# A change to a kernel

A Trainium2 kernel in Tile. Each change is traced through the code before it is run; then its result is given, and at the end why.

## The inputs

From the reference program:

~~~python
D_MODEL = 1024
BATCH = 1
SEQ = 256
DEPTH = 1
PLE_DIM = 256
EPS = 1e-6
SSD_HEADS = 16
SSD_HEAD_DIM = 64
SSD_INNER = SSD_HEADS * SSD_HEAD_DIM
SSD_GROUPS = 2
SSD_STATE = 64
SSD_CONV = 4
SSD_CHUNK = 128
SSD_CONV_CH = SSD_INNER + 2 * SSD_GROUPS * SSD_STATE
ATT_HEADS = 16
ATT_HEAD_DIM = 64
ATT_INNER = ATT_HEADS * ATT_HEAD_DIM
MOBA_BLOCK = 256
MOBA_TOPK = 3
MOBA_QCHUNK = 16
ROPE_THETA = 10000.0
IN_SPLITS = (SSD_INNER, SSD_CONV_CH, SSD_HEADS, ATT_INNER, ATT_INNER, ATT_INNER, D_MODEL, D_MODEL)
IN_WIDTH = 7440
N_GROUPS = 4
EXPERTS_PER_GROUP = 8
TOPK_IN_GROUP = 2
D_EXPERT = 256
kernel_name = "hybrid_ssd_moba_hiermoe_block"
~~~

The reference program's inputs, by name, type and shape:

~~~text
x: float32 [1, 256, 1024]
p: float32 [1, 1, 256, 256]
positions: int32 [1, 256]
attn_norm_w: float32 [1, 1024]
w_in: float32 [1, 1024, 7440]
conv_w: float32 [1, 4, 1280]
conv_b: float32 [1, 1280]
dt_bias: float32 [1, 16]
a_log: float32 [1, 16]
d_skip: float32 [1, 16]
ssd_norm_w: float32 [1, 1024]
w_ssd_out: float32 [1, 1024, 1024]
w_attn_out: float32 [1, 1024, 1024]
w_out: float32 [1, 1024, 1024]
moe_norm_w: float32 [1, 1024]
w_router_group: float32 [1, 1024, 4]
b_router_group: float32 [1, 4]
w_router_expert: float32 [1, 1024, 32]
b_router_expert: float32 [1, 32]
w_exp_gate: float32 [1, 4, 8, 1024, 256]
w_exp_up: float32 [1, 4, 8, 1024, 256]
w_exp_down: float32 [1, 4, 8, 256, 1024]
ple_norm_w: float32 [1, 1024]
w_ple: float32 [1, 256, 1024]
w_ple_gate: float32 [1, 1024, 1024]
final_norm_w: float32 [1024]
~~~

## The kernel

This version passes the check below. Parts that the changes do not touch are left out, as marked.

~~~python
from collections import deque
import numpy as np
import concourse.bass as bass
import concourse.tile as tile
from concourse import mybir
from concourse.bass import ds
F32 = mybir.dt.float32
F32R = mybir.dt.float32r
BF16 = mybir.dt.bfloat16
I32 = mybir.dt.int32
U32 = mybir.dt.uint32
AF = mybir.ActivationFunctionType
OP = mybir.AluOpType
AX = mybir.AxisListType
ET = mybir.EngineType
PSUM = bass.MemoryType.PSUM
DRAM = bass.MemoryType.DRAM
P = 128
D = 1024
S = 256
NT = S // P
NK = D // P
NE = 32
CAP = 32
PREFETCH = {117: 2, 133: 4, 149: 2, 153: 2, 161: 2, 165: 2}
SPLIT_AHEAD = 2
SPLIT_UNTIL = 28
LOAD_AHEAD = 4
LOAD_UNTIL = 24
NPRE = 16
FIRST = 1
NF1 = (3, 0)
NT1 = (5, 0)
SPLIT_FIRST = 60
PLE_AT = 84
NRING = 19
NROUND = S // CAP
MAXOV = 16
EPS = 1e-6
NPAGE = 23
NQUART = 6
BIG = -1.0e30
MAGIC = 12582912.0
IN_CHUNKS = (
    [("t0", 2304, 464), ("bc", 2048, 256), ("x0", 1024, 512), ("x1", 1536, 512)]
    + [(f"t{i}", 2304 + 464 + 448 * (i - 1), 448) for i in range(1, 6)]
    + [("t6", 5008, 384)]
    + [("z0", 0, 512), ("z1", 512, 512)]
    + [("gs0", 5392, 512), ("gs1", 5904, 512), ("ga0", 6416, 512), ("ga1", 6928, 512)]
)
CST = {}
_o = 0
for _n, _w in (("ident", 128), ("tris", 128), ("ones", 128), ("slot1", 32), ("io32", 32), ("gid", 32), ("io16", 16),
               ("eid", 1), ("r32", 8)):
    CST[_n] = (_o, _w)
    _o += _w
CSTW = _o
CSA = {}
_o = 0
# ... lines 60 to 62 left out
CSAW = _o
PAR = {}
# ... lines 65 to 69 left out
PARW = _o
# ... lines 71 to 83 left out
def split_row_blocks(w, cols):
    out = []
    for c0, cw in cols:
        for h in range(2):
            out.append(w[h * 512:(h + 1) * 512, c0:c0 + cw].reshape(4, P, cw).transpose(1, 0, 2).reshape(-1))
    return np.concatenate(out)
def feature_cols(v):
    return v.reshape(-1, P).T
def lay_out(a):
# ... lines 93 to 96 left out
    def put(n, v):
        m, d = (CST, c) if n in CST else (CSA, ca)
        d[:, m[n][0]:m[n][0] + m[n][1]] = v
    put("ident", np.eye(P))
    put("triu", i[:, None] <= i[None, :])
    put("tris", i[:, None] < i[None, :])
# ... lines 103 to 109 left out
    put("eid", i[:, None])
    put("r32", CAP * np.arange(1, 9))
    f = lambda n: np.asarray(a[n])[0]
    par = np.concatenate([
# ... lines 114 to 124 left out
    return {
# ... lines 126 to 132 left out
        "anw": f("attn_norm_w")[None],
        "fnw": np.asarray(a["final_norm_w"])[None],
        "wr": wr.reshape(P, NK, 36),
        "w_in": split_row_blocks(f("w_in"), [(c0, cw) for _, c0, cw in IN_CHUNKS]),
# ... lines 137 to 145 left out
def build(tc, nc, A, out):
    from contextlib import ExitStack
    with ExitStack() as ctx:
        ctx.enter_context(tc.manual_schedule(engines={ET.SP}))
        emit(ctx, tc, nc, A, out)
def emit(ctx, tc, nc, A, out):
    V, SC, PE, G, SP = nc.vector, nc.scalar, nc.tensor, nc.gpsimd, nc.sync
    kp = ctx.enter_context(tc.tile_pool(name="keep", bufs=1))
    sm = ctx.enter_context(tc.tile_pool(name="small", bufs=2))
    pgp = ctx.enter_context(tc.tile_pool(name="pages", bufs=NPAGE))
    qp = ctx.enter_context(tc.tile_pool(name="quarter", bufs=NQUART))
    psp = ctx.enter_context(tc.tile_pool(name="psum", bufs=1, space=PSUM))
    drp = ctx.enter_context(tc.tile_pool(name="dram", bufs=1, space=DRAM))
    def pg(shape, name, dt=F32):
        return pgp.tile([P] + shape, dt, tag="pg", name=name)
    def qt(shape, name, dt=F32):
        return qp.tile([P] + shape, dt, tag="qt", name=name)
    def acc(name, n=2):
        return [psp.tile([P, 512], F32, tag="acc", name=f"{name}_{i}", bufs=4) for i in range(n)]
    def ps1(shape, name, parts=P, dt=F32):
        return psp.tile([parts] + shape, dt, tag="s", name=name, bufs=2)
    def ps2(shape, name, parts=P, dt=F32):
        return psp.tile([parts] + shape, dt, tag="pt", name=name, bufs=1)
    def ps3(shape, name, parts=P):
        return psp.tile([parts] + shape, F32, tag="o", name=name, bufs=1)
    mm = lambda o, l, r, start, stop: PE.matmul(o, l, r, start=start, stop=stop, skip_group_check=True)
    def mmh(o, l, r, start, stop):
        with tc.high_priority(offset=FIRST):
            mm(o, l, r, start, stop)
    def late(f):
        return lambda *a, **k: tc.keep_in_program_order(f(*a, **k))
    cst = kp.tile([P, CSTW], F32, name="cst")
    par = kp.tile([P, PARW], F32, name="par")
    C = lambda n: cst[:, CST[n][0]:CST[n][0] + CST[n][1]]
    R = lambda n: par[:, PAR[n][0]:PAR[n][0] + PAR[n][1]]
    x_sb = pg([NT, D], "x_sb")
    early = pg([2048], "early")
    E_ = lambda n: early[:, CSA[n][0]:CSA[n][0] + CSA[n][1]]
    eo = [CSAW]
    def et(shape, parts=P):
        n = int(np.prod(shape))
        a = early[0:parts, eo[0]:eo[0] + n]
        eo[0] += n
        assert eo[0] <= 2048
        if len(shape) == 1:
            return a
        names = "abcd"[:len(shape)]
        return a.rearrange(f"p ({' '.join(names)}) -> p {' '.join(names)}", **dict(zip(names, shape)))
    xn = pg([NT, D], "xn")
    anb = pg([D], "anb")
    spread = lambda n: bass.AP(tensor=A[n].tensor, offset=A[n].offset, ap=[[0, P], [1, D]])
    SP.dma_start(x_sb[:, 0, :], A["x"][0:P, :])
    SP.dma_start(anb, spread("anw"))
    SP.dma_start(cst, A["cst"])
    SP.dma_start(par, A["par"])
    ident = C("ident")
    blocks = []
    off = 0
    for n, c0, cw in IN_CHUNKS:
        for h in range(2):
            blocks.append((n, h, "w_in", off, cw))
            off += P * 4 * cw
    for src in ("w_so", "w_ao"):
        for c in range(2):
            for h in range(2):
                blocks.append((f"{src}{c}", h, src, (c * 2 + h) * P * 2048, 512))
    for h in range(2):
        for c in range(2):
            blocks.append((f"w_o{c}", h, "w_o", (c * 2 + h) * P * 2048, 512))
    raws, his, los = {}, {}, {}
    def w_load(b):
        n, h, src, off, cw = blocks[b]
        t = pg([4, cw], f"wr{b}")
        raws[b] = t
        tf = t.rearrange("p k c -> p (k c)")
        for o, n in ((0, 2 * cw), (2 * cw, 2 * cw)) if b == 0 else ((0, 4 * cw),):
            SP.dma_start(tf[:, o:o + n], bass.AP(tensor=A[src].tensor, offset=A[src].offset + off + o,
                                                 ap=[[4 * cw, P], [1, n]]))
            if b == 0 and o == 0:
                SP.dma_start(x_sb[:, 1, :], A["x"][P:2 * P, :])
    def split(hi, lo, raw, pieces, scales=None):
        n = raw.shape[1]
        if scales is not None:
            for i in range(n):
                sc = scales[:, i:i + 1]
# ... lines 231 to 238 left out
    def w_split(b):
        cw = blocks[b][4]
        his[b], los[b] = pg([4, cw], f"wh{b}", F32R), pg([4, cw], f"wl{b}", F32R)
        with tc.high_priority(offset=SPLIT_FIRST if b > 2 else 1):
            split(his[b], los[b], raws.pop(b), 4 if b < 2 else 2)
    w_load(0)
    w_load(1)
    pos_i = kp.tile([P, NT], I32, name="pos_i")
    SP.dma_start(pos_i, A["pos"])
    rank_c = kp.tile([P, 2 * P], BF16, name="rank_c")
    SP.dma_start(rank_c, A["rank_c"])
    SP.dma_start(early[:, 0:CSAW], A["csa"])
    mhalf = kp.tile([P, 4], F32, name="mhalf")
    G.memset(mhalf, -0.5)
    def rms_inv(ss, n, scale, eps, name, E=V):
        v = sm.tile([P, n], F32, name="v" + name, tag="rv")
        r = sm.tile([P, n], F32, name="r" + name, tag="rr")
        E.tensor_scalar(v, ss, scale, eps, op0=OP.mult, op1=OP.add)
        G.tensor_tensor(r, v, mhalf[:, 0:n], op=OP.pow)
        return r
# ... lines 259 to 261 left out
    def norm_factor(t):
        ss = sm.tile([P, 1], F32, name=f"ss{t}", tag="ss")
        if t:
            for j in range(2):
                s = slice(512 * j, 512 * j + 512)
                G.tensor_tensor(xn[:, t, s], x_sb[:, t, s], anb[:, s], op=OP.mult)
        SC.activation(sq1 if t else xn[:, t, :], x_sb[:, t, :], AF.Square, accum_out=ss)
        inv1[t] = rms_inv(ss, 1, 1.0 / D, EPS, f"a{t}", G if t else V)
    def norm_transpose(t):
        ts_ = slice(t * P, (t + 1) * P)
        for j in range(2):
            s = slice(512 * j, 512 * j + 512)
            if t:
                SC.activation(xn[:, t, s], xn[:, t, s], AF.Copy, scale=inv1[t])
            else:
                V.scalar_tensor_tensor(xn[:, t, s], x_sb[:, t, s], inv1[t], anb[:, s], op0=OP.mult, op1=OP.mult)
        for j in range(2):
            pt = ps1([4, P], f"hTp{t}{j}")
            for k4 in range(4):
                k = 4 * j + k4
                PE.transpose(pt[:, k4, :], xn[:, t, k * P:(k + 1) * P], ident)
            ks = slice(4 * j, 4 * j + 4)
            SC.copy(hT_hi[:, ks, ts_], pt)
            V.tensor_tensor(hT_lo[:, ks, ts_], pt, hT_hi[:, ks, ts_].bitcast(F32), op=OP.subtract)
    start = tc.manual_schedule(engines={ET.PE, ET.Activation, ET.DVE})
    start.__enter__()
    norm_factor(0)
    norm_transpose(0)
    cwh = et([50])
    CW = lambda tap, f: cwh[:, tap * 10 + f:tap * 10 + f + 1]
    CB = lambda f: cwh[:, 40 + f:41 + f]
    trig = {}
    def emit_trig():
        W = NT * 32
# ... lines 296 to 301 left out
        posf = sm.tile([P, NT], F32, name="posf", tag="posf")
# ... lines 303 to 307 left out
        V.tensor_tensor(a12[:, 1], ang, a1, op=OP.subtract)
        for c, part in enumerate(two_over_pi_parts()):
            V.tensor_scalar(pr[:, c], a12.rearrange("p a w -> p (a w)"), part, None, op0=OP.mult)
        V.tensor_scalar(rd, pr, MAGIC, MAGIC, op0=OP.add, op1=OP.subtract)
        V.tensor_tensor(pr, pr, rd, op=OP.subtract)
        V.tensor_reduce(fr, pr.rearrange("p c (a w) -> p w (c a)", a=2), axis=AX.X, op=OP.add)
        for i, sh in enumerate((0.25, 0.0)):
            V.tensor_scalar(q[:, i], fr, sh, None, op0=OP.add)
        V.tensor_scalar(r2, q, MAGIC, MAGIC, op0=OP.add, op1=OP.subtract)
        V.tensor_tensor(q, q, r2, op=OP.subtract)
        V.tensor_scalar(q, q, 0.4999999, -0.4999999, op0=OP.min, op1=OP.max)
        cs = et([NT, 64])
        sn = et([NT, 64])
        for i, dst in enumerate((cs, sn)):
            SC.activation(dst[:, :, 32:64], q[:, i].rearrange("p (t f) -> p t f", t=NT), AF.Sin, scale=2.0 * np.pi)
        V.tensor_copy(cs[:, :, 0:32], cs[:, :, 32:64])
        V.tensor_scalar(sn[:, :, 0:32], sn[:, :, 32:64], -1.0, None, op0=OP.mult)
        trig["cs"], trig["sn"] = cs, sn
    T = {}
    def fm_chunk(b0, nf, rhs_hi, rhs_lo, name):
        ps = [t.rearrange("p (f s) -> p f s", f=2) for t in acc(name, nf // 2)]
        for h in range(2):
            ensure(b0 + h)
            hi, lo = his[b0 + h], los[b0 + h]
            for k4 in range(4):
                k = 4 * h + k4
                for f in range(nf):
                    fs = slice(f * P, (f + 1) * P)
                    st = k == 0 and f % 2 == 0
                    o = ps[f // 2][:, f % 2, :]
                    mmh(o, hi[:, k4, fs], rhs_hi[:, k, :], st, False)
                    mmh(o, hi[:, k4, fs], rhs_lo[:, k, :], False, False)
                    mmh(o, lo[:, k4, fs], rhs_hi[:, k, :], False, k == NK - 1)
                yield
            his.pop(b0 + h), los.pop(b0 + h)
        T[name] = ps
    def tm_chunk(b0, cw, name):
        ps = acc(name)
        order = [(h, t) for h in range(2) for t in range(NT)]
        for h, t in sorted(order, key=lambda a: a[1]) if b0 == 0 else order:
            ensure(b0 + h, 0 if b0 == 0 and t == 0 else None)
            hi, lo = his[b0 + h], los[b0 + h]
            for k4 in range(4):
                k = 4 * h + k4
                ts_ = slice(t * P, (t + 1) * P)
                o = ps[t][:, 0:cw]
                mmh(o, hT_hi[:, k, ts_], hi[:, k4, :], k == 0, False)
                mmh(o, hT_hi[:, k, ts_], lo[:, k4, :], False, False)
                mmh(o, hT_lo[:, k, ts_], hi[:, k4, :], False, k == NK - 1)
                if k4 % 2:
                    yield
                if b0 == 0 and (k, t) == NF1:
                    norm_factor(1)
                if b0 == 0 and (k, t) == NT1:
                    norm_transpose(1)
            if t == NT - 1:
# ... lines 364 to 366 left out
    def ensure(b, ahead=None):
        if ahead is None:
            ahead = SPLIT_AHEAD if b < SPLIT_UNTIL else 1
        while splitted[0] <= min(b + ahead, len(blocks) - 1):
            while loaded[0] <= min(splitted[0] + (LOAD_AHEAD if b < LOAD_UNTIL else 1), len(blocks) - 1):
                w_load(loaded[0])
                loaded[0] += 1
            w_split(splitted[0])
            splitted[0] += 1
    def conv_silu(ps, raw, u, f0, nf, name):
        for i in range(nf // 2):
            SC.copy(raw[:, 2 * i:2 * i + 2], ps[i])
        for f in range(nf):
            SC.activation(u[:, f, :], ps[f // 2][:, f % 2, :], AF.Identity, scale=CW(3, f0 + f), bias=CB(f0 + f))
        for f in range(nf):
            for d in (1, 2, 3):
                V.scalar_tensor_tensor(u[:, f, d:S], raw[:, f, 0:S - d], CW(3 - d, f0 + f), u[:, f, d:S],
                                       op0=OP.mult, op1=OP.add)
        SC.activation(raw, u, AF.Tanh)
        V.scalar_tensor_tensor(u, raw, 1.0, u, op0=OP.add, op1=OP.mult)
    def ev_bc():
        ssd_s = pg([4, 512], "ssd_s")
        T["ssd_s"] = ssd_s
        raw = ssd_s[:, 0].rearrange("p (f s) -> p f s", f=2)
        T["bc"] = ssd_s[:, 1].rearrange("p (f s) -> p f s", f=2)
        conv_silu(T.pop("ps_bc"), raw, T["bc"], 8, 2, "bc")
    def ev_x(c):
        if c == 0:
            T["xraw"] = pg([NK, S], "xraw")
            T["xs"] = pg([NK, S], "xsT")
        s = slice(4 * c, 4 * c + 4)
        conv_silu(T.pop(f"ps_x{c}"), T["xraw"][:, s], T["xs"][:, s], 4 * c, 4, f"x{c}")
        if c == 1:
            T.pop("xraw")
# ... lines 401 to 418 left out
    def ev_z(c):
        ps = T.pop(f"ps_z{c}")
        if c == 0:
            T["gz"] = pg([NK, S], "gz")
        for i in range(2):
            g = T["gz"][:, 4 * c + 2 * i:4 * c + 2 * i + 2]
            SC.activation(g, ps[i], AF.Tanh, scale=0.5)
            V.scalar_tensor_tensor(g, g, 1.0, ps[i], op0=OP.add, op1=OP.mult)
    def ev_g(n, c):
        ps = T.pop(f"ps_{n}{c}")
        if c == 0:
            T["t" + n] = pg([NK, S], "t" + n)
        for i in range(2):
            SC.activation(T["t" + n][:, 4 * c + 2 * i:4 * c + 2 * i + 2], ps[i], AF.Tanh, scale=0.5)
# ... lines 433 to 438 left out
        SC.activation(u, ab, AF.Exp, scale=-1.0)
        V.tensor_scalar(d, u, 2.0, None, op0=OP.add)
        V.reciprocal(d, d)
        V.tensor_tensor(s, u, d, op=OP.mult)
        V.tensor_tensor(z, s, s, op=OP.mult)
# ... lines 444 to 446 left out
        V.scalar_tensor_tensor(q, q, 2.0, s, op0=OP.add, op1=OP.mult)
# ... lines 448 to 454 left out
    def ssd():
# ... lines 456 to 473 left out
        scr = drp.tile([16, NT, P], F32, name="scr")
        SP.dma_start(scr, acT)
        LT = []
# ... lines 477 to 497 left out
        for c in range(NT):
            for j in range(2):
                px = ps1([4, P], f"xtok{c}{j}")
                for f in range(4):
                    PE.transpose(px[:, f, :], xs[:, 4 * j + f, c * P:(c + 1) * P], ident)
                V.tensor_tensor(Xdt[:, c, 512 * j:512 * j + 512].rearrange("p (h d) -> p h d", d=64),
                                px.rearrange("p f (a d) -> p (f a) d", d=64),
                                dt[:, c, 8 * j:8 * j + 8, None].to_broadcast([P, 8, 64]), op=OP.mult)
                yield
        XC = pg([NT, D], "XC")
# ... lines 508 to 551 left out
    def ssd_norm():
        y, gz = T.pop("xs"), T.pop("gz")
        pss = ps2([2, NT, 64], "ssq")
        for g in range(2):
            s = slice(4 * g, 4 * g + 4)
            V.tensor_tensor(y[:, s], y[:, s], gz[:, s], op=OP.mult)
            SC.activation(gz[:, s], y[:, s], AF.Square)
            sr = qt([S], f"sr{g}")
            V.tensor_reduce(sr, gz[:, s].rearrange("p f t -> p t f"), axis=AX.X, op=OP.add)
            yield
            for t in range(NT):
                mm(pss[:, g, t, :], sr[:, t * P:(t + 1) * P], C("ones")[:, 0:64], True, True)
        sc_ = sm.tile([P, 4], F32, name="ssqc", bufs=1)
        V.tensor_copy(sc_.rearrange("p (g t) -> p g t", g=2), pss[:, :, :, 0])
        inv = rms_inv(sc_, 4, 1.0 / 512, 4 * EPS, "ssd")
        for _ in range(3):
            yield
        pib = ps1([4, P], "invb")
        for j in range(4):
            PE.transpose(pib[:, j, :], inv[:, j:j + 1].to_broadcast([P, P]), ident)
        hi, lo = pg([NK, S], "yn_hi", F32R), pg([NK, S], "yn_lo", F32R)
        for f in range(NK):
# ... lines 574 to 582 left out
    def rope(w):
        src = T.pop(w)
        dst = pg([NK, S], f"rT{w}")
        for t in range(NT):
            xv = src[:, t, :].rearrange("p (h d) -> p h d", d=64)
            tt = pg([2, 16, 64], f"ro{w}{t}")
            t1, t2 = tt[:, 0], tt[:, 1]
# ... lines 590 to 597 left out
            for j in range(2):
                pt = ps2([4, P], f"rt{w}{t}{j}")
                for f in range(4):
                    PE.transpose(pt[:, f, :], t1f[:, (4 * j + f) * P:(4 * j + f + 1) * P], ident)
                SC.copy(dst[:, 4 * j:4 * j + 4, t * P:(t + 1) * P], pt)
                yield
        T[f"r{w}"] = dst
    cm0 = E_("cmask")
    cm1 = early[:, CSA["zero"][0]:CSA["zero"][0] + 256]
    def attention():
        qT, kT, v = T.pop("r0"), T.pop("r1"), T.pop(2)
        OT_hi, OT_lo = pg([NK, S], "OT_hi", F32R), pg([NK, S], "OT_lo", F32R)
        H = 16
        pexp, ptT, po = {}, {}, {}
        def scores(h):
            f, b = h // 2, slice(64 * (h % 2), 64 * (h % 2) + 64)
# ... lines 614 to 616 left out
            m = sm.tile([P, 2], F32, name=f"m{h}", tag="m", bufs=3)
            sm_ = qt([3 * P], f"sm{h}")
            V.tensor_tensor_reduce(out=sm_[:, 0:P], in0=s[:, 0:P], in1=cm0, scale=1.0, scalar=-3.0e38, op0=OP.add, op1=OP.max, accum_out=m[:, 0:1])
            V.tensor_tensor_reduce(out=sm_[:, P:], in0=s[:, P:], in1=cm1, scale=1.0, scalar=-3.0e38, op0=OP.add, op1=OP.max, accum_out=m[:, 1:2])
            nm = sm.tile([P, 2], F32, name=f"nm{h}", tag="nm", bufs=3)
            V.tensor_scalar(nm, m, -0.125, None, op0=OP.mult)
            e = qt([3 * P], f"e{h}")
            su = sm.tile([P, 2], F32, name=f"su{h}", tag="su", bufs=3)
            SC.activation(e[:, 0:P], sm_[:, 0:P], AF.Exp, scale=0.125, bias=nm[:, 0:1], accum_out=su[:, 0:1])
            SC.activation(e[:, P:], sm_[:, P:], AF.Exp, scale=0.125, bias=nm[:, 1:2], accum_out=su[:, 1:2])
            V.reciprocal(su, su)
            V.tensor_scalar(e[:, 0:P], e[:, 0:P], su[:, 0:1], None, op0=OP.mult)
            V.tensor_scalar(e[:, P:], e[:, P:], su[:, 1:2], None, op0=OP.mult)
            pexp[h] = e
        def trans(h):
            e = pexp.pop(h)
            pt = ps2([3, P], f"eT{h}")
            for j in range(3):
                PE.transpose(pt[:, j, :], e[:, j * P:(j + 1) * P], ident)
            t = qt([3, P], f"eTs{h}")
            (SC.copy if h % 2 else V.tensor_copy)(t, pt)
            ptT[h] = t
        def pv(f):
            o = ps3([S], f"o{f}")
            for j in range(2):
                for hh in range(2):
                    h = 2 * f + hh
                    t = ptT[h].rearrange("p a b -> p (a b)")
                    r = (0, S) if j == 0 else (S, 3 * P)
                    mm(o[64 * hh:64 * hh + 64, j * P:S], v[:, j, 64 * h:64 * h + 64], t[:, r[0]:r[1]], j == 0, j == 1)
            for hh in range(2):
                ptT.pop(2 * f + hh)
            SC.copy(OT_hi[:, f, :], o)
            V.tensor_tensor(OT_lo[:, f, :], o, OT_hi[:, f, :].bitcast(F32), op=OP.subtract)
        for h in range(H + 3):
# ... lines 652 to 654 left out
            if 0 <= h - 1 < H:
                trans(h - 1)
                yield
            if h >= 3 and h % 2:
                pv((h - 3) // 2)
                yield
        T["OT_hi"], T["OT_lo"] = OT_hi, OT_lo
    EW = {}
    nload = [0]
    def expert_load():
        i = nload[0]
        if i >= 3 * NE:
            return
        nload[0] += 1
        q, r = divmod(i, 12)
        e, w = 4 * q + r % 4, "gud"[r // 4]
        if w == "d":
            t = pg([2, D], f"wd{e}")
            SP.dma_start(t, A["w_d"][e].rearrange("(p c) d -> p c d", c=2))
        else:
            t = pg([NK, 256], f"w{w}{e}")
            SP.dma_start(t, A["w_" + w][e].rearrange("(p k) f -> p k f", k=NK))
        EW[w, e] = t
    sides = deque()
    def step(n=1):
        for _ in range(n):
            while sides:
                try:
                    next(sides[0])
                    break
                except StopIteration:
                    sides.popleft()
    step_no = [0]
    PRE = PREFETCH
    def run(gen, rate=1):
        for _ in gen:
            step(rate)
            step_no[0] += 1
            for _ in range(PRE.get(step_no[0], 0)):
                expert_load()
    b = 0
    T["dtv"] = kp.tile([P, NT, 16], F32, name="dtv")
    for n, c0, cw in IN_CHUNKS:
        if n[0] == "t":
            run(tm_chunk(b, cw, "ps_" + n))
            if n == "t0":
                xn = anb = None
                start.__exit__(None, None, None)
        else:
            run(fm_chunk(b, cw // P, hT_hi, hT_lo, "ps_" + n))
        b += 2
# ... lines 706 to 723 left out
        elif n[0] == "z":
            ev_z(int(n[1]))
            if n == "z1":
                sides.appendleft(ssd_norm())
        else:
            ev_g(n[:2], int(n[2]))
    hT_hi = hT_lo = None
    for c in range(2):
        run(fm_chunk(b, 4, T["yn_hi"], T["yn_lo"], f"ps_so{c}"))
        b += 2
        for i, ps in enumerate(T.pop(f"ps_so{c}")):
            o = T["tgs"][:, 4 * c + 2 * i:4 * c + 2 * i + 2]
            V.scalar_tensor_tensor(o, o, 1.0, ps, op0=OP.add, op1=OP.mult)
# ... lines 737 to 740 left out
    for c in range(2):
        run(fm_chunk(b, 4, T["OT_hi"], T["OT_lo"], f"ps_ao{c}"))
        b += 2
        ta, ts_ = T["tga"], T["tgs"]
        for i, ps in enumerate(T.pop(f"ps_ao{c}")):
            s = slice(4 * c + 2 * i, 4 * c + 2 * i + 2)
            V.scalar_tensor_tensor(ta[:, s], ta[:, s], 1.0, ps, op0=OP.add, op1=OP.mult)
# ... lines 748 to 750 left out
    for n in ("tga", "tgs", "OT_hi", "OT_lo"):
        T.pop(n)
    wrw = qt([NK, 64], "wrw")
    G.memset(wrw, 0.0)
    SP.dma_start(wrw[:, :, 0:36], A["wr"])
# ... lines 756 to 758 left out
    def out_proj():
        for h, c, t in [(h, c, t) for h in range(2) for c in range(2) for t in range(NT)]:
            bb = b + 2 * h + c
            ensure(bb)
            hi, lo = his[bb], los[bb]
            for k4 in range(4):
                k = 4 * h + k4
                o = pso(t, c)
                ts_ = slice(t * P, (t + 1) * P)
                mm(o, mT_hi[:, k, ts_], hi[:, k4, :], k == 0, False)
                mm(o, mT_hi[:, k, ts_], lo[:, k4, :], False, False)
                mm(o, mT_lo[:, k, ts_], hi[:, k4, :], False, k == NK - 1)
                if k4 % 2:
                    yield
            if t == NT - 1:
# ... lines 774 to 777 left out
    lg = kp.tile([P, NT, 40], F32, name="lg")
    G.memset(lg[:, :, 4:8], BIG)
    mk = kp.tile([P, NT, NE], BF16, name="mk")
    comb = kp.tile([P, NT, NE], F32, name="comb")
    rk1 = kp.tile([P, NT, NE], F32, name="rk1")
    fac = kp.tile([P, NT, 2], F32, name="fac")
    xmT = pg([NK, S], "xmT")
    xm_hi, xm_lo = pg([NT, D], "xm_hi", F32R), pg([NT, D], "xm_lo", F32R)
    def tn(shape, name, dt=F32):
        return sm.tile([P] + shape, dt, name=name, tag=name.rstrip("01"), bufs=2)
    later, plgs, invm = [], [], []
    for t in range(NT):
        ts_ = slice(t * P, (t + 1) * P)
        ssm = tn([2], f"ssm{t}")
        plg = (ps2 if t else ps3)([64], f"plg{t}")
        for c in range(2):
            s = slice(512 * c, 512 * c + 512)
            V.scalar_tensor_tensor(x_sb[:, t, s], pso(t, c), 0.5, x_sb[:, t, s], op0=OP.mult, op1=OP.add)
            SC.activation(pso(t, c), x_sb[:, t, s], AF.Square, accum_out=ssm[:, c:c + 1])
            SC.copy(xm_hi[:, t, s], x_sb[:, t, s])
            V.tensor_tensor(xm_lo[:, t, s], x_sb[:, t, s], xm_hi[:, t, s].bitcast(F32), op=OP.subtract)
        for j in range(2):
            pt = ps1([4, P], f"xmT{t}{j}")
            for k4 in range(4):
                PE.transpose(pt[:, k4, :], x_sb[:, t, 4 * j + k4::NK], ident)
            (SC.copy if j else V.tensor_copy)(xmT[:, 4 * j:4 * j + 4, ts_], pt)
        for k in range(NK):
            mm(plg, xmT[:, k, ts_], wrw[:, k, :], k == 0, k == NK - 1)
# ... lines 806 to 811 left out
    for t in range(NT):
        plg, inv = plgs[t], invm[t]
        V.scalar_tensor_tensor(lg[:, t, 0:4], plg[:, 0:4], inv, R("br")[:, 0:4], op0=OP.mult, op1=OP.add)
        V.scalar_tensor_tensor(lg[:, t, 8:40], plg[:, 4:36], inv, R("br")[:, 4:36], op0=OP.mult, op1=OP.add)
        g8, gi = tn([8], f"g8{t}"), tn([8], f"gi{t}", U32)
        V.max(g8, lg[:, t, 0:8])
# ... lines 818 to 826 left out
        V.scalar_tensor_tensor(mk[:, t, :], C("io32"), ei[:, 1:2], oh1, op0=OP.is_equal, op1=OP.add)
        prk = (ps2 if t else ps3)([NE], f"prk{t}")
        if t:
            mm(prk, onesb, mk[:, 0, :], True, False)
        mm(prk, trisb, mk[:, t, :], t == 0, True)
        V.scalar_tensor_tensor(rk1[:, t, :], prk, 1.0, mk[:, t, :], op0=OP.add, op1=OP.mult)
        def combine(t=t, g8=g8, e8=e8, ei=ei, oh1=oh1):
            ng = tn([1], f"ng{t}")
            V.tensor_scalar(ng, g8[:, 0:1], -1.0, None, op0=OP.mult)
            ge, gs = tn([4], f"ge{t}"), tn([1], f"gs{t}")
            SC.activation(ge, lg[:, t, 0:4], AF.Exp, bias=ng, accum_out=gs)
            d2 = tn([1], f"dd{t}")
            V.tensor_tensor(d2, e8[:, 1:2], e8[:, 0:1], op=OP.subtract)
            SC.activation(d2, d2, AF.Exp)
            V.scalar_tensor_tensor(gs, d2, 1.0, gs, op0=OP.add, op1=OP.mult)
            w = tn([2], f"ww{t}")
            V.reciprocal(w[:, 0:1], gs)
            V.tensor_tensor(w[:, 1:2], d2, w[:, 0:1], op=OP.mult)
            oh2 = tn([NE], f"oh2{t}")
            V.tensor_tensor(oh2, mk[:, t, :], oh1, op=OP.subtract)
            V.tensor_scalar(oh2, oh2, w[:, 1:2], None, op0=OP.mult)
            V.scalar_tensor_tensor(comb[:, t, :], oh1, w[:, 0:1], oh2, op0=OP.mult, op1=OP.add)
        later.append(combine)
    plgs = None
    xmT = pso = psos = None
    def gather(dst, rhs_of, n, name):
        for j in range(4):
            pgt = acc(f"gat{name}{j}", 1)[0][:, 0:2 * n].rearrange("p (k n) -> p k n", k=2)
            for t in range(NT):
                for k2 in range(2):
                    for i, src in enumerate((xm_hi, xm_lo)):
                        mm(pgt[:, k2, :], src[:, t, 2 * j + k2::NK], rhs_of(t), t + k2 + i == 0,
                           t == NT - 1 and i == 1)
            for k2 in range(2):
                k = 2 * j + k2
                if j % 2:
                    SC.activation(dst[:, k, :], pgt[:, k2, :], AF.Copy, scale=R("mnw")[:, k:k + 1])
                else:
                    V.tensor_scalar(dst[:, k, :], pgt[:, k2, :], R("mnw")[:, k:k + 1], None, op0=OP.mult)
    def factors(sel, n, name):
        pf = ps3([2], "pf" + name, parts=n)
        for t in range(NT):
            mm(pf, sel(t).bitcast(F32), fac[:, t, :], t == 0, t == NT - 1)
        f = sm.tile([P, 2], F32, name="f" + name, tag="f", bufs=2)
        V.tensor_copy(f[0:n], pf)
        return f
    def hidden(pgu, f, n, name):
        hq = qt([512], "hq" + name)
        hd = hq[:, 0:256]
        SC.activation(hd[0:n], pgu[:, 0:256], AF.Tanh, scale=f[0:n, 0:1])
        V.scalar_tensor_tensor(hd[0:n], hd[0:n], 1.0, pgu[:, 0:256], op0=OP.add, op1=OP.mult)
        V.scalar_tensor_tensor(hd[0:n], hd[0:n], f[0:n, 1:2], pgu[:, 256:512], op0=OP.mult, op1=OP.mult)
        pt = ps2([2, n], "hdT" + name)
        for c in range(2):
            PE.transpose(pt[:, c, :], hd[0:n, c::2], ident[0:n, 0:n])
        hT = hq[:, 256:512].rearrange("p (c n) -> p c n", c=2)
        SC.copy(hT[:, :, 0:n], pt)
        return hT
    def weights_T(sq, n, name):
        pw = ps2([NT, P], "swT" + name, parts=n)
        for t in range(NT):
            PE.transpose(pw[:, t, :], sq[:, t * n:(t + 1) * n], ident)
        sw = sq[:, 256:512].rearrange("p (t n) -> p t n", t=NT)
        SC.copy(sw[0:n], pw)
        return sw
    def scatter(sw, y, n, name):
        for t in range(NT):
            for c, po in enumerate(acc(f"sca{name}{t}")):
                s = slice(512 * c, 512 * c + 512)
                mm(po, sw[0:n, t, :], y[c][0:n], True, True)
                V.tensor_tensor(x_sb[:, t, s], x_sb[:, t, s], po, op=OP.add)
    hTg = {}
    def gather_pair(q):
        g = pg([NK, 256], f"hTg{q}")
        sel = qt([NT, 8, CAP], f"sel{q}", F32R)
        for t in range(NT):
            V.tensor_tensor(sel[:, t], rk1[:, t, 4 * q:4 * q + 8, None].to_broadcast([P, 8, CAP]),
                            C("slot1")[:, None, :].to_broadcast([P, 8, CAP]), op=OP.is_equal)
        gather(g, lambda t: sel[:, t].rearrange("p e c -> p (e c)"), 256, str(q))
        hTg[q], hTg[q + 1] = (g, sel), (g, sel)
    def quad(q):
        if q % 2 == 0:
            gather_pair(q)
        g, sel = hTg.pop(q)
        sel = sel[:, :, 4 * (q % 2):4 * (q % 2) + 4, :]
        o0 = P * (q % 2)
        es = range(4 * q, 4 * q + 4)
        pgu = ps1([512], f"gu{q}")
        for i, w in enumerate("gu"):
            for k in range(NK):
                for j, e in enumerate(es):
                    mm(pgu[32 * j:32 * j + 32, 256 * i:256 * i + 256], g[:, k, o0 + 32 * j:o0 + 32 * j + 32],
                       EW[w, e][:, k, :], k == 0, k == NK - 1)
            for e in es:
                EW.pop((w, e))
            prefetch(4)
        sq = qt([512], f"selw{q}")
        for t in range(NT):
            V.tensor_tensor(sq[:, t * P:(t + 1) * P].rearrange("p (e c) -> p e c", e=4), sel[:, t].bitcast(F32),
                            comb[:, t, 4 * q:4 * q + 4, None].to_broadcast([P, 4, CAP]), op=OP.mult)
        sw = weights_T(sq, P, str(q))
        f = factors(lambda t: sel[:, t].rearrange("p e c -> p (e c)"), P, str(q))
        hT = hidden(pgu, f, P, str(q))
        py = acc(f"py{q}")
        for js in ((0, 1, 2, 3),) if q < 7 else ((0, 1, 2), (3,)):
            for c in range(2):
                for n in range(2):
                    for j in js:
                        mm(py[n][32 * j:32 * j + 32, :], hT[:, c, 32 * j:32 * j + 32],
                           EW["d", 4 * q + j][:, c, 512 * n:512 * n + 512], c == 0, c == 1)
        for e in es:
            EW.pop(("d", e))
        prefetch(4)
        y = [qt([512], f"ye{q}{c}") for c in range(2)]
        for c in range(2):
            (V.tensor_copy if c else SC.copy)(y[c], py[c])
        scatter(sw, y, P, str(q))
    PG_ORDER = [(0, 0), (0, 1), (1, 0), (1, 1)]
    pgraw, tail = [], {}
    def ple_load():
        tail["pin"] = qt([NT, 256], "pin")
        SP.dma_start(tail["pin"], A["p"].rearrange("(t p) f -> p t f", p=P))
        tail["wple"] = pg([2, D], "wple")
        SP.dma_start(tail["wple"], A["w_ple"].rearrange("(k p) d -> p k d", p=P))
    def ple_gate_load():
        for kh, c in PG_ORDER:
            raw = pg([4, 512], f"pgr{kh}{c}")
            SP.dma_start(raw.rearrange("p k c -> p (k c)"),
                         bass.AP(tensor=A["w_pg"].tensor, offset=A["w_pg"].offset + (2 * c + kh) * P * 2048,
                                 ap=[[2048, P], [1, 2048]]))
            pgraw.append(raw)
        tail["fnw"] = pg([D], "fnwb")
        SP.dma_start(tail["fnw"], spread("fnw"))
    def prefetch(n):
        for _ in range(n):
            if nload[0] < 3 * NE:
                expert_load()
                if nload[0] == PLE_AT:
                    ple_load()
                if nload[0] == 3 * NE:
                    ple_gate_load()
    def overflow_rounds():
        pc = ps3([NE], "ocount", parts=1)
        for t in range(NT):
            mm(pc, onesb[:, 0:1], mk[:, t, :], t == 0, t == NT - 1)
        more = qt([512], "omore")[0:1, 0:8 * NE].rearrange("p (e r) -> p e r", r=8)
        total = tn([1], "ototal")[0:1]
        V.tensor_tensor(more, pc[:, :, None].to_broadcast([1, NE, 8]),
                        C("r32")[0:1, None, :].to_broadcast([1, NE, 8]), op=OP.is_gt)
        V.tensor_reduce(total, more.rearrange("p e r -> p (e r)"), axis=AX.X, op=OP.add)
        nov_i = kp.tile([1, 1], I32, name="nov")
        V.tensor_copy(nov_i, total)
        nov = nc.values_load(nov_i, min_val=0, max_val=MAXOV - 1,
                             skip_runtime_bounds_check_because="512 choices fill at most 15 rounds beyond the first")
        with tc.For_i(0, nov, 1) as it:
            pc = ps2([1], "ocnt", parts=NE)
            for t in range(NT):
                mm(pc, mk[:, t, :], onesb[:, 0:1], t == 0, t == NT - 1)
            ind = tn([8], "oind")[0:NE]
            cnt = tn([1], "ocn")[0:NE]
            V.tensor_copy(cnt, pc)
            V.tensor_scalar(ind, C("r32")[0:NE], cnt, None, op0=OP.is_lt)
            ext = tn([1], "oext")[0:NE]
            V.tensor_reduce(ext, ind, axis=AX.X, op=OP.add)
            pb = ps2([1], "obase", parts=NE)
            mm(pb, C("tris")[0:NE, 0:NE], ext, True, True)
            base = tn([1], "obs")[0:NE]
            V.tensor_copy(base, pb)
            posr = tn([8], "opos")[0:NE]
            V.tensor_scalar(posr, C("io16")[0:NE, 0:8], base, None, op0=OP.add)
            oh = qt([512], "ooh")[0:NE, 0:8 * MAXOV].rearrange("p (r i) -> p r i", r=8)
            V.tensor_tensor(oh, C("io16")[0:NE, None, :].to_broadcast([NE, 8, MAXOV]),
                            posr[:, :, None].to_broadcast([NE, 8, MAXOV]), op=OP.is_equal)
            V.tensor_tensor(oh, oh, ind[:, :, None].to_broadcast([NE, 8, MAXOV]), op=OP.mult)
            rhs = tn([2 * MAXOV], "orhs")[0:NE]
            V.tensor_reduce(rhs[:, 0:MAXOV], oh.rearrange("p r i -> p i r"), axis=AX.X, op=OP.add)
            V.tensor_scalar(rhs[:, 0:MAXOV], rhs[:, 0:MAXOV], C("eid")[0:NE], None, op0=OP.mult)
            V.tensor_tensor(oh, oh, C("r32")[0:NE, :, None].to_broadcast([NE, 8, MAXOV]), op=OP.mult)
            V.tensor_reduce(rhs[:, MAXOV:2 * MAXOV], oh.rearrange("p r i -> p i r"), axis=AX.X, op=OP.add)
            pl = ps2([2 * MAXOV], "olist")
            mm(pl, C("ones")[0:NE, :], rhs, True, True)
            lst = kp.tile([P, 2 * MAXOV], F32, name="olst")
            V.tensor_copy(lst, pl)
            lsi = kp.tile([1, 2 * MAXOV], I32, name="olsi")
            V.tensor_copy(lsi, pl[0:1, :])
            e = nc.values_load(lsi[0:1, ds(it, 1)], engines=[ET.SP, ET.DVE], min_val=0, max_val=NE - 1,
                               skip_runtime_bounds_check_because="an index of an expert")
            ow = pg([2048], "ow")
            wgu, wd = ow.rearrange("p (k f) -> p k f", k=NK), ow.rearrange("p (c d) -> p c d", c=2)
            cur = sm.tile([P, NT, 2], F32, name="ocur", bufs=1)
            off = sm.tile([P, 1], F32, name="ooff", bufs=1)
            V.tensor_copy(off, lst[:, ds(it + MAXOV, 1)])
            V.tensor_copy(cur[:, :, 0:1], rk1[:, :, ds(e, 1)])
            V.tensor_copy(cur[:, :, 1:2], comb[:, :, ds(e, 1)])
            so = sm.tile([P, NT, CAP], F32R, name="oso", bufs=1)
            sow = qt([512], "osow")
            slots = sm.tile([P, CAP], F32, name="oslt", bufs=1)
            V.tensor_scalar(slots, C("slot1"), off, None, op0=OP.add)
            for t in range(NT):
                V.tensor_scalar(so[:, t], slots, cur[:, t, 0:1], None, op0=OP.is_equal)
                V.tensor_scalar(sow[:, t * CAP:(t + 1) * CAP], so[:, t].bitcast(F32), cur[:, t, 1:2], None, op0=OP.mult)
            g = qt([NK, CAP], "ohTg")
            gather(g, lambda t: so[:, t], CAP, "o")
            pgu = ps1([512], "guo", parts=CAP)
            for i, w in enumerate(("w_g", "w_u")):
                SP.dma_start(wgu, A[w][ds(e, 1)].rearrange("a (p k) f -> p (a k) f", k=NK))
                for k in range(NK):
                    mm(pgu[:, 256 * i:256 * i + 256], g[:, k, :], wgu[:, k, :], k == 0, k == NK - 1)
            SP.dma_start(wd, A["w_d"][ds(e, 1)].rearrange("a (p c) d -> p (a c) d", c=2))
            sw = weights_T(sow, CAP, "o")
            f = factors(lambda t: so[:, t], CAP, "o")
            hT = hidden(pgu, f, CAP, "o")
            y = [qt([512], f"yo{c}") for c in range(2)]
            for n in range(2):
                s = slice(512 * n, 512 * n + 512)
                py = ps1([512], f"pyo{n}", parts=CAP)
                for c in range(2):
                    mm(py, hT[:, c, 0:CAP], wd[:, c, s], c == 0, c == 1)
                SC.copy(y[n][0:CAP], py)
            scatter(sw, y, CAP, "o")
    prefetch(NPRE - nload[0])
    while later:
        later.pop(0)()
    overflow_rounds()
    prefetch(NRING - nload[0])
    for q in range(7):
        quad(q)
    pin, wple = tail["pin"], tail.pop("wple")
    ppt = ps2([2, S], "ppT")
    for k in range(2):
        for t in range(NT):
            PE.transpose(ppt[:, k, t * P:(t + 1) * P], pin[:, t, k * P:(k + 1) * P], ident)
    pT = qt([2, S], "pT")
    SC.copy(pT, ppt)
    pe_ = pg([NT, D], "pemb")
    for t in range(NT):
        for c in range(2):
            s = slice(512 * c, 512 * c + 512)
            pp = ps3([512], f"pp{t}{c}")
            for k in range(2):
                mm(pp, pT[:, k, t * P:(t + 1) * P], wple[:, k, s], k == 0, k == 1)
            SC.activation(pe_[:, t, s], pp, AF.Copy, scale=0.5)
    wple = None
    quad(7)
    x3_hi, x3_lo = pg([NK, S], "x3_hi", F32R), pg([NK, S], "x3_lo", F32R)
    inv3 = []
    junk = pg([NT, D], "junk3")
    for t in range(NT):
        ts_ = slice(t * P, (t + 1) * P)
        for j in range(2):
            pt = ps1([4, P], f"x3T{t}{j}")
            for k4 in range(4):
                k = 4 * j + k4
                PE.transpose(pt[:, k4, :], x_sb[:, t, k * P:(k + 1) * P], ident)
            ks = slice(4 * j, 4 * j + 4)
            SC.copy(x3_hi[:, ks, ts_], pt)
            V.tensor_tensor(x3_lo[:, ks, ts_], pt, x3_hi[:, ks, ts_].bitcast(F32), op=OP.subtract)
    gw = []
    for i, (kh, c) in enumerate(PG_ORDER):
        hi, lo = pg([4, 512], f"pgh{i}", F32R), pg([4, 512], f"pgl{i}", F32R)
        split(hi, lo, pgraw[i], 4, R("pnw")[:, 4 * kh:4 * kh + 4])
        gw.append((hi, lo))
    for t in range(NT):
        ss = tn([1], f"ss3{t}")
        SC.activation(junk[:, t, :], x_sb[:, t, :], AF.Square, accum_out=ss)
        inv = rms_inv(ss, 1, 1.0 / D, EPS, f"p{t}")
        hinv = tn([1], f"hinv{t}")
        V.tensor_scalar(hinv, inv, 0.5, None, op0=OP.mult)
        inv3.append(hinv)
    fnw = tail["fnw"]
    for t in range(NT):
        pgate = acc(f"pgate{t}")
        ts_ = slice(t * P, (t + 1) * P)
        for kh, c in PG_ORDER if t == 0 else sorted(PG_ORDER, key=lambda b: b[1]):
            hi, lo = gw[PG_ORDER.index((kh, c))]
            o = pgate[c]
            for k4 in range(4):
                k = 4 * kh + k4
                mm(o, x3_hi[:, k, ts_], hi[:, k4, :], k == 0, False)
                mm(o, x3_hi[:, k, ts_], lo[:, k4, :], False, False)
                mm(o, x3_lo[:, k, ts_], hi[:, k4, :], False, k == NK - 1)
        ss = tn([2], f"ssf{t}")
        fin = pg([2, D], f"fin{t}")
        for c in range(2):
            s = slice(512 * c, 512 * c + 512)
            th = fin[:, 0, s]
            SC.activation(th, pgate[c], AF.Tanh, scale=inv3[t])
            V.scalar_tensor_tensor(th, th, 1.0, pe_[:, t, s], op0=OP.add, op1=OP.mult)
            V.tensor_tensor(x_sb[:, t, s], x_sb[:, t, s], th, op=OP.add)
            SC.activation(th, x_sb[:, t, s], AF.Square, accum_out=ss[:, c:c + 1])
        st = tn([1], f"sst{t}")
        V.tensor_tensor(st, ss[:, 0:1], ss[:, 1:2], op=OP.add)
        inv = rms_inv(st, 1, 1.0 / D, EPS, f"f{t}")
        for c in range(2):
            s = slice(512 * c, 512 * c + 512)
            V.scalar_tensor_tensor(fin[:, 1, s], x_sb[:, t, s], inv, fnw[:, s], op0=OP.mult, op1=OP.mult)
            SP.dma_start(out[t * P:(t + 1) * P, s], fin[:, 1, s])
def kernel(**inputs):
    import concourse.bacc as bacc
    from concourse.bass_utils import run_bass_kernel_spmd
    nc = bacc.Bacc("TRN2", target_bir_lowering=False, num_devices=1)
    arrays = lay_out(inputs)
    aps = {n: nc.dram_tensor("in_" + n, v.shape, mybir.dt.from_np(v.dtype), kind="ExternalInput").ap()
           for n, v in arrays.items()}
    out = nc.dram_tensor("out", (S, D), F32, kind="ExternalOutput").ap()
    with tile.TileContext(nc, schedule_with_timeline_sim=True) as tc:
        build(tc, nc, aps, out)
    r = run_bass_kernel_spmd(nc, [{"in_" + n: np.ascontiguousarray(v) for n, v in arrays.items()}], core_ids=[0])
    return r.results[0]["out"].reshape(1, S, D)
~~~

## The check

Each version is built for the chip and then run in the instruction-level simulator with its race detector on. The run must end, and the outputs must be finite and agree with the reference within bounds. A version can fail by a data race, a semaphore race, a deadlock, NaN or inf, wrong values, a read of memory that it has not written, or a refusal by the build. The simulator fills memory that was never written with NaN and refuses most reads of bytes that still belong to an earlier tile. Tile gives a tile its slot at its first write; tiles of one tag take their slots in the order in which the code first writes them, while other ready work may be reordered; a deadlock over slots is found when the kernel is built. The race detector takes semaphore waits and drains, with what follows from them, as order. Queue order serves between TensorE's matmuls and transposes, except in the row-tile case below; on another engine it does not order a compute instruction's write after an earlier compute instruction's read, whatever the distance. It also counts as data races, when nothing orders them, two engines on one PSUM bank and 32-partition quadrant, reads included; two matmuls from different row tiles of one tiling mode into one bank and quadrant; and two Pool instructions in which different Q7 cores both read or both write the same 16 partitions, the cores being counted from each operand's start partition. A wait on an engine's compute instruction covers its earlier compute instructions. Most reads of SBUF or PSUM bytes last written under another tensor's name are refused, padding included.

## Change 1, to the kernel above

~~~diff
--- before.py
+++ after.py
@@ -850,13 +850,15 @@
     plgs = None
     xmT = pso = psos = None
     def gather(dst, rhs_of, n, name):
+        whole = xm_lo is None
         for j in range(4):
             pgt = acc(f"gat{name}{j}", 1)[0][:, 0:2 * n].rearrange("p (k n) -> p k n", k=2)
             for t in range(NT):
                 for k2 in range(2):
-                    for i, src in enumerate((xm_hi, xm_lo)):
-                        mm(pgt[:, k2, :], src[:, t, 2 * j + k2::NK], rhs_of(t), t + k2 + i == 0,
-                           t == NT - 1 and i == 1)
+                    for i, src in enumerate((x_sb,) if whole else (xm_hi, xm_lo)):
+                        sel = rhs_of(t)
+                        mm(pgt[:, k2, :], src[:, t, 2 * j + k2::NK], sel.bitcast(F32) if whole else sel,
+                           t + k2 + i == 0, t == NT - 1 and (whole or i == 1))
             for k2 in range(2):
                 k = 2 * j + k2
                 if j % 2:
@@ -894,16 +896,25 @@
             for c, po in enumerate(acc(f"sca{name}{t}")):
                 s = slice(512 * c, 512 * c + 512)
                 mm(po, sw[0:n, t, :], y[c][0:n], True, True)
-                V.tensor_tensor(x_sb[:, t, s], x_sb[:, t, s], po, op=OP.add)
+                V.tensor_tensor(y_sb[:, t, s], y_sb[:, t, s], po, op=OP.add)
     hTg = {}
     def gather_pair(q):
+        nonlocal xm_hi, xm_lo, y_sb
         g = pg([NK, 256], f"hTg{q}")
         sel = qt([NT, 8, CAP], f"sel{q}", F32R)
         for t in range(NT):
             V.tensor_tensor(sel[:, t], rk1[:, t, 4 * q:4 * q + 8, None].to_broadcast([P, 8, CAP]),
                             C("slot1")[:, None, :].to_broadcast([P, 8, CAP]), op=OP.is_equal)
         gather(g, lambda t: sel[:, t].rearrange("p e c -> p (e c)"), 256, str(q))
+        if q == 0:
+            xm_hi = xm_lo = None
+            y_sb = pg([NT, D], "y_sb")
+            for t in range(NT):
+                V.tensor_copy(y_sb[:, t], x_sb[:, t])
+            overflow_rounds()
+            prefetch(NRING - nload[0])
         hTg[q], hTg[q + 1] = (g, sel), (g, sel)
+    y_sb = None
     def quad(q):
         if q % 2 == 0:
             gather_pair(q)
@@ -974,6 +985,7 @@
         V.tensor_tensor(more, pc[:, :, None].to_broadcast([1, NE, 8]),
                         C("r32")[0:1, None, :].to_broadcast([1, NE, 8]), op=OP.is_gt)
         V.tensor_reduce(total, more.rearrange("p e r -> p (e r)"), axis=AX.X, op=OP.add)
+        more = None
         nov_i = kp.tile([1, 1], I32, name="nov")
         V.tensor_copy(nov_i, total)
         nov = nc.values_load(nov_i, min_val=0, max_val=MAXOV - 1,
@@ -1003,6 +1015,7 @@
             V.tensor_scalar(rhs[:, 0:MAXOV], rhs[:, 0:MAXOV], C("eid")[0:NE], None, op0=OP.mult)
             V.tensor_tensor(oh, oh, C("r32")[0:NE, :, None].to_broadcast([NE, 8, MAXOV]), op=OP.mult)
             V.tensor_reduce(rhs[:, MAXOV:2 * MAXOV], oh.rearrange("p r i -> p i r"), axis=AX.X, op=OP.add)
+            oh = None
             pl = ps2([2 * MAXOV], "olist")
             mm(pl, C("ones")[0:NE, :], rhs, True, True)
             lst = kp.tile([P, 2 * MAXOV], F32, name="olst")
@@ -1032,6 +1045,7 @@
                 SP.dma_start(wgu, A[w][ds(e, 1)].rearrange("a (p k) f -> p (a k) f", k=NK))
                 for k in range(NK):
                     mm(pgu[:, 256 * i:256 * i + 256], g[:, k, :], wgu[:, k, :], k == 0, k == NK - 1)
+            g = None
             SP.dma_start(wd, A["w_d"][ds(e, 1)].rearrange("a (p c) d -> p (a c) d", c=2))
             sw = weights_T(sow, CAP, "o")
             f = factors(lambda t: so[:, t], CAP, "o")
@@ -1047,8 +1061,6 @@
     prefetch(NPRE - nload[0])
     while later:
         later.pop(0)()
-    overflow_rounds()
-    prefetch(NRING - nload[0])
     for q in range(7):
         quad(q)
     pin, wple = tail["pin"], tail.pop("wple")
@@ -1077,7 +1089,7 @@
             pt = ps1([4, P], f"x3T{t}{j}")
             for k4 in range(4):
                 k = 4 * j + k4
-                PE.transpose(pt[:, k4, :], x_sb[:, t, k * P:(k + 1) * P], ident)
+                PE.transpose(pt[:, k4, :], y_sb[:, t, k * P:(k + 1) * P], ident)
             ks = slice(4 * j, 4 * j + 4)
             SC.copy(x3_hi[:, ks, ts_], pt)
             V.tensor_tensor(x3_lo[:, ks, ts_], pt, x3_hi[:, ks, ts_].bitcast(F32), op=OP.subtract)
@@ -1088,7 +1100,7 @@
         gw.append((hi, lo))
     for t in range(NT):
         ss = tn([1], f"ss3{t}")
-        SC.activation(junk[:, t, :], x_sb[:, t, :], AF.Square, accum_out=ss)
+        SC.activation(junk[:, t, :], y_sb[:, t, :], AF.Square, accum_out=ss)
         inv = rms_inv(ss, 1, 1.0 / D, EPS, f"p{t}")
         hinv = tn([1], f"hinv{t}")
         V.tensor_scalar(hinv, inv, 0.5, None, op0=OP.mult)
@@ -1112,14 +1124,14 @@
             th = fin[:, 0, s]
             SC.activation(th, pgate[c], AF.Tanh, scale=inv3[t])
             V.scalar_tensor_tensor(th, th, 1.0, pe_[:, t, s], op0=OP.add, op1=OP.mult)
-            V.tensor_tensor(x_sb[:, t, s], x_sb[:, t, s], th, op=OP.add)
-            SC.activation(th, x_sb[:, t, s], AF.Square, accum_out=ss[:, c:c + 1])
+            V.tensor_tensor(y_sb[:, t, s], y_sb[:, t, s], th, op=OP.add)
+            SC.activation(th, y_sb[:, t, s], AF.Square, accum_out=ss[:, c:c + 1])
         st = tn([1], f"sst{t}")
         V.tensor_tensor(st, ss[:, 0:1], ss[:, 1:2], op=OP.add)
         inv = rms_inv(st, 1, 1.0 / D, EPS, f"f{t}")
         for c in range(2):
             s = slice(512 * c, 512 * c + 512)
-            V.scalar_tensor_tensor(fin[:, 1, s], x_sb[:, t, s], inv, fnw[:, s], op0=OP.mult, op1=OP.mult)
+            V.scalar_tensor_tensor(fin[:, 1, s], y_sb[:, t, s], inv, fnw[:, s], op0=OP.mult, op1=OP.mult)
             SP.dma_start(out[t * P:(t + 1) * P, s], fin[:, 1, s])
 def kernel(**inputs):
     import concourse.bacc as bacc
~~~

### Trace

1. The hunks in order.
- `gather`: adds `whole = xm_lo is None`. When set, the stationary operand is `x_sb` (F32) and the moving one is `sel.bitcast(F32)`, one matmul per (t, k2) instead of two. PSUM tag `acc`.
- `scatter`: accumulates into `y_sb` instead of `x_sb`.
- `gather_pair`: at `q == 0`, after the gather, drops `xm_hi`/`xm_lo`, allocates `y_sb` (tag `pg`), copies `x_sb` into it, calls `overflow_rounds()` and `prefetch(NRING - nload[0])`.
- `more`, `oh`, `g` set to None in `overflow_rounds`: names of `qt` tiles only.
- The two calls before the quad loop are removed.
- Tail: the `x3T` transposes, the `ss3` Square and the final adds, Squares and scale use `y_sb`.

2. What did the original gathers read? `xm_hi`/`xm_lo` are copies of `x_sb` made in the router loop after `x_sb += 0.5*pso`. After the change no printed line writes `x_sb` past that loop, since `scatter` and the tail write `y_sb`. So the gathers at q = 2, 4, 6 and in the overflow loop see the same tokens, now in one piece. `y_sb` is fully written by the two `tensor_copy` calls before the first `scatter`, which is either in the overflow loop or at the end of `quad(0)`. Every tail use of `x_sb` is renamed. The `nonlocal` names all have bindings in `emit`; `y_sb = None` executes before `quad(0)`.

3. Accumulation flags with `whole`. Order for one j: (t0,k0) start, (t0,k1), (t1,k0), (t1,k1). With n = 256 the two k2 halves are columns 0:256 and 256:512 of one bank. The Trainium skill, "PSUM — Partial Sum Buffer", states that a start matmul clears the written-bits of the whole bank on the quadrants it writes, and that a later matmul overwrites where the bit is clear. Output M is 128, all four quadrants. (t0,k1) overwrites, both t1 matmuls add. For n = 32 the columns are 0:32 and 32:64, with the same result. The sums are right.

4. Operand legality. `src[:, t, 2*j + k2::NK]` on `x_sb` is [128,128], step 8 along the row, F32; the moving operand is [128,256] or [128,32], bitcast to F32. Both sides share a dtype and live in SBUF; N ≤ 512. `factors` uses `sel(t).bitcast(F32)` as an operand already, and the selector holds only 0 and 1, so the bits are exact under either view. The bitcast keeps the tensor's name.

5. Neighbours of the new copies. They run on VectorE, read `x_sb` (last written by VectorE in the router loop) and make the first write of `y_sb`. These are tile accesses that Tile tracks. The removed block held no waits of its own; both calls reappear inside `gather_pair(0)`.

6. Page count at the first gather, limit `NPAGE = 23`. `PREFETCH` sums to 2+4+2+2+2+2 = 14, `prefetch(NPRE - nload[0])` lifts this to 16 expert pages. Original at the loop: `x_sb`, `xm_hi`, `xm_lo`, 16 experts, `ow` = 20; then 19 experts + 3 + `hTg0` = 23. New: `x_sb`, `xm_hi`, `xm_lo`, 16, `hTg0` = 20. `y_sb` makes 21 at worst. The `xm` pages have their last reader in gather 0. At the loop: `x_sb`, `y_sb`, `hTg0`, 16, `ow` = 20. After the prefetch to 19: `x_sb`, `y_sb`, `hTg0`, 19 = 22, one below the original.

7. Steady state of pages. Resident pages were three (`x_sb`, `xm_hi`, `xm_lo`) and are now two. In `quad(0)`: g experts 0–3 freed, 4 loaded; u freed, 4 loaded; d freed, 4 loaded; the ring stays at 19 and `nload` reaches 31. `hTg2` is written after `hTg0`'s last read in `quad(1)`, so 22 again. At q = 6 the original released two pages after the last gather; the new code releases `x_sb` there, leaving `y_sb` alone where the original left `x_sb` alone. `nload` before quad q is 19 + 12q: 84 (`PLE_AT`) falls in `quad(5)`, where `wple` takes a page; the original then counts 19 + 3 + 1 + 1 = 24 nominally. That exceeds 23, so resolve it: loads wait for a slot, and `prefetch(4)` runs one page behind until later matmuls or the death of `hTg4` after the u matmuls of `quad(5)` free one. The new code needs 23 there. From `quad(6)` on, the counts are equal: 96 is reached at 91 + 5. Does the name `x_sb` staying bound hold its page through the tail? Releases are generated from a tile's accessors, and the last accessor is gather 6. If a bound name did matter, the tail has `x_sb`, `y_sb`, `pe_`, `fnw`, four raws, two `x3`, `junk`, eight `gw`, two `fin` = 21, and during `quad(7)` about 12 experts, `hTg6`, `wple`, `pe_`, 5 tail loads and 2 = 22. Both fit.

8. Quarter count, limit `NQUART = 6`. `sel0` is now live across the overflow loop, since `quad(0)` and `quad(1)` read it later, leaving five slots. `qt` tiles in the body in first-write order: `ooh`, `osow`, `ohTg`, `hqo`, `yo0`, `yo1`; `omore` dies before the loop. `ooh` is last read by the second `tensor_reduce` into `rhs`, before `osow` is written. `ohTg` is last read by the u matmuls, before `hqo` is written in `hidden`, which depends on `pgu`. At `scatter` the live set is `sel0`, `osow` (holds `sw`), `hqo` (until the last `pyo` matmul), `yo0`, `yo1` = 5. Even with `ohTg` counted it is 6. The added None assignments end the names `more`, `oh` and `g` at those points as well. `wrw` was last read by the `plg` matmuls in the printed lines; if the name kept its slot, the set would be `wrw`, `sel0`, `osow`, `hqo`, `yo0`, `yo1` = 6, still within the pool thanks to `g = None`.

9. PSUM across the loop. `pgt` tiles of gather 0 are evacuated into `hTg0` before it; `pgu` of `quad(0)` is allocated after `gather_pair` returns. `ocount` (tag `o`) follows `prk0`, read already. No PSUM tile of the quad is open when the loop starts, so tags `s`, `pt`, `o`, `acc` are as free as before.

10. Names inside `gather_pair`. `g` and `sel` there are locals, separate from `g` in `overflow_rounds`; `hTg[0]`, `hTg[1]` get the right pair. `later` (the `comb` writes) still runs before `quad(0)`, and `fac` is written in left-out lines of the router section, whose position is unchanged. Loop trips it = 0..nov−1 each read `x_sb` unchanged and add to `y_sb`; addition order against the quads is the same as before (overflow first).

11. Weighing. No printed line gives a race, an unwritten read or a wrong sum. The tightest places are the `qt` pool with `sel0` held over the dynamic loop, closed by the count of 5 to 6 in step 8, and the new F32 gather matmul, closed by `sel.bitcast(F32)` matching `x_sb` and the single start flag `t + k2 + i == 0`. A slot deadlock at build is the remaining possibility. The forecast is a pass.

Verdict before the run: it passes the check (chance of passing: 77 in 100).

### Result

The version deadlocked.

~~~text
DeadlockException: Deadlock detected!
Tile ooh_3312 (needed by I-3285, BassTileLoopBlock from kernel.py::993) is waiting for a slot of tag 'qt' of pool 'quarter' (bufs=6); only 1 of that tag's slots is held (by sel0_3219), but this control-flow block can't start until as many are free as its body uses.
If the tiles on a line above must be live at the same time, raise bufs= for their tag or give some of them another tag.
  line 1144, in kernel: with tile.TileContext(nc, schedule_with_timeline_sim=True) as tc:
~~~

## Trying a fix

The message says that ooh, first of the loop body's qt tiles, waits while sel0 holds one slot of six: five are free, but the block starts only when as many are free as its body uses. The body writes six: ooh, osow, ohTg, hqo, yo0, yo1; so the whole pool is likely reserved. The change put overflow_rounds() between gather 0, which reads sel0, and quad(0) and quad(1), which read it again. Step 8 counted the tiles alive at points inside the body, not the reservation at its start. A repair can leave no quarter tile held over the loop. Its contents depend only on rk1 and slot1, unchanged by the loop, so the selector can be released after gather 0 and rebuilt after the loop, without raising bufs.

~~~diff
--- before.py
+++ after.py
@@ -899,14 +899,17 @@
                 V.tensor_tensor(y_sb[:, t, s], y_sb[:, t, s], po, op=OP.add)
     hTg = {}
+    def selectors(q, name):
+        sel = qt([NT, 8, CAP], name, F32R)
+        for t in range(NT):
+            V.tensor_tensor(sel[:, t], rk1[:, t, 4 * q:4 * q + 8, None].to_broadcast([P, 8, CAP]),
+                            C("slot1")[:, None, :].to_broadcast([P, 8, CAP]), op=OP.is_equal)
+        return sel
     def gather_pair(q):
         nonlocal xm_hi, xm_lo, y_sb
         g = pg([NK, 256], f"hTg{q}")
-        sel = qt([NT, 8, CAP], f"sel{q}", F32R)
-        for t in range(NT):
-            V.tensor_tensor(sel[:, t], rk1[:, t, 4 * q:4 * q + 8, None].to_broadcast([P, 8, CAP]),
-                            C("slot1")[:, None, :].to_broadcast([P, 8, CAP]), op=OP.is_equal)
+        sel = selectors(q, f"sel{q}")
         gather(g, lambda t: sel[:, t].rearrange("p e c -> p (e c)"), 256, str(q))
         if q == 0:
-            xm_hi = xm_lo = None
+            sel = xm_hi = xm_lo = None
             y_sb = pg([NT, D], "y_sb")
             for t in range(NT):
@@ -914,4 +917,5 @@
             overflow_rounds()
             prefetch(NRING - nload[0])
+            sel = selectors(q, "selagain")
         hTg[q], hTg[q + 1] = (g, sel), (g, sel)
     y_sb = None
~~~

The first selector's last reader is now gather 0, so all six quarter slots can be free when the loop block starts, as in the original. The second copy is written after the loop, and the quads then hold what they held before. Pages are unchanged: 19 held beside the one that the body first writes, out of 23. The remaining risk is another reservation, or a later page deadlock, that the first message hid. Chance of passing: 83 in 100.

The patched version passed the check.

The pass confirms that the loop builds once `sel0` is released, and that the sums hold; the patched version was not run on a chip. It cures the fault for the check and keeps the change. It gives up reuse of the first selector: two VectorE compares run again after the loop. Another place to mend is the pool of `sel`: a tag of its own would also free the `qt` slot, given the space.

## Why change 1 failed

The rule that decides comes from the message: a control-flow block starts only when as many slots of a tag are free as its body uses. The refusal at five free slots and the pass with `NQUART = 6` and none held put that use at six, which equals both the number of `qt` tiles in the body and the size of the pool. At most four of them are live together. Before the change the loop ran ahead of `quad(0)`, with no `sel` written.

On a chip. The build stops while the instructions are being ordered, so no program exists and nothing reaches a chip.

The trace in hindsight. Step 8 stood on the fault: it wrote "`sel0` is now live across the overflow loop" and "leaving five slots", and listed six `qt` tiles in the body. It then closed on a live set of 5, assuming without a check that slots are handed out inside a `tc.For_i` body by peak liveness, as in unrolled code. Six body tiles against `NQUART = 6` were an exact fit, to which the change added one holder. The entry rule itself appears only in the message.

Step 8's "thanks to `g = None`" is unsupported: the message shows `sel0` as the one holder, so `wrw` held no slot, and the None assignments did not avert the deadlock. Step 11 named the `qt` pool among the tightest places and accepted that closure. Step 6's page counts at the loop do not depend on the assumption: the body first writes one `pg` tile, `ow`, with 19 of 23 pages held outside it. No second fault showed in the run of the patched version.

To carry over. When a dynamic loop is moved to a point where a tile of a shared pool tag that its body does not use is still live, compare the number of tiles of that tag that the body first writes, or the tag's `bufs` where that is smaller, not their peak liveness, with the slots left free at loop entry. The cap is needed: this body writes eight `acc` tiles, four in `gather` and four in `scatter`, and the loop builds with `bufs=4`.
